# A change to a kernel

A Trainium2 kernel in Tile. Each change is traced through the code before it is run; then its result is given, and at the end why.

## The inputs

From the reference program:

~~~python
D_MODEL = 1024
BATCH = 1
SEQ = 256
DEPTH = 2
N_MIXERS = 2
N_RWKV_LAYERS = (DEPTH + 1) // 2
N_ATTN_LAYERS = DEPTH // 2
RMS_EPS = 1e-6
N_MOD = 6
RWKV_HEAD = 64
RWKV_HEADS = D_MODEL // RWKV_HEAD
D_DECAY_LORA = 64
D_AAA_LORA = 64
D_GATE_LORA = 128
RWKV_GN_EPS = 64e-5
N_DIRS = 2
N_SHIFT_MIX = 6
ATTN_GROUPS = ((128, 1), (512, 4), (2048, 16))
N_GROUPS = len(ATTN_GROUPS)
ATTN_HEADS = 8
ATTN_HEAD_DIM = D_MODEL // ATTN_HEADS
QKV_WIDTH = N_GROUPS * 3 * ATTN_HEADS * ATTN_HEAD_DIM
Q_BLOCK = 64
NEG_INF = -1e30
N_EXPERT_GROUPS = 4
EXPERTS_PER_GROUP = 8
TOP_K_INNER = 2
D_EXPERT = D_MODEL // 4
GRID_W = 64
CTX_LEN = 256
N_MIXERS_2 = 3
N_MOD_2 = 9
NORM_EPS = 1e-6
D_FF = 2816
FFT_GROUPS = 8
FFT_GROUP_W = D_MODEL // FFT_GROUPS
RET_HEADS = D_MODEL // 256
RET_DK = D_MODEL // RET_HEADS
RET_DV = 2 * RET_DK
RET_HK = RET_HEADS * RET_DK
RET_HV = RET_HEADS * RET_DV
RET_CHUNK = 128
ROPE_BASE = 10000.0
ROPE_FREQS = RET_DK // 4
S5_GROUP = 16
S5_STATE = 64
def setup_inputs(seed=0):
    out = dict(first_inputs(seed))
    for name, value in second_inputs(seed + 1).items():
        if name != "x":
            out[name + "_2"] = value
    return out
def setup_inputs(seed=0):
    import zlib
    import numpy as np
    out = dict(_drawn_inputs(seed))
    spreads = {}
    factors = {'norm_tm_g': 4.731,
     'rw_w1': 2.727,
     'rw_w2': 2.856,
     'rw_ln_w': 7.3,
     'rw_ln_b': 31.014,
     'moe_router_g_b': 34.595,
     'moe_router_e_b': 34.355,
     'final_g': 2.745,
     'norm_g_2': 5.314,
     'final_norm_g_2': 8.622,
     'norm_cm_g': 7.6}
    for name, (base, spread) in spreads.items():
        noise = np.random.default_rng([zlib.crc32(name.encode()), seed]).standard_normal(out[name].shape)
        drawn = base * np.exp(spread * noise) if base else spread * noise
        out[name] = jnp.asarray(drawn.astype(out[name].dtype))
    for name, factor in factors.items():
        out[name] = (out[name] * factor).astype(out[name].dtype)
    return out
~~~

## The kernel

This version passes the check below. Parts that the changes do not touch are left out, as marked.

~~~python
import math
from contextlib import ExitStack, contextmanager, nullcontext
import numpy as np
import concourse.bass as bass
from concourse import mybir
F32 = mybir.dt.float32
F32R = mybir.dt.float32r
I32 = mybir.dt.int32
AF = mybir.ActivationFunctionType
OP = mybir.AluOpType
AX = mybir.AxisListType
PSUM = bass.MemoryType.PSUM
P = 128
EPS = 1e-6
def f32(ap):
    return ap.bitcast(F32)
LOADED, STREAMED, NARROW = 16, 48, 8
class Pool:
    def __init__(self, pool, bufs, small):
        self.pool, self.bufs, self.small, self.sizes = pool, bufs, small, {}
    def tile(self, shape, dtype, name, bufs=None):
        n = math.prod(shape[1:])
        m = -(-n // 8) * 8 if self.small else -(-n // 64) * 64
        b = self.bufs if bufs is None else bufs
        if self.small and m >= 512 and name not in self.sizes:
            self.align()
        self.sizes[name] = max(self.sizes.get(name, 0), b * m)
        if n == m:
            return self.pool.tile(shape, dtype, name=name, bufs=b)
        t = self.pool.tile([P, m], dtype, name=name, bufs=b)[:, :n]
        if len(shape) > 2:
            axes = "abcdef"[:len(shape) - 1]
            t = t.rearrange(f"p ({' '.join(axes)}) -> p {' '.join(axes)}", **dict(zip(axes[1:], shape[2:])))
        return t
    def align(self):
        rest = -sum(self.sizes.values()) % 64
        if rest:
            self.tile([P, rest], F32, f"rest{len(self.sizes)}", 1)
@contextmanager
def sbuf(tc, name, bufs, small=False, side=None, **how):
    with tc.tile_pool(name=name, bufs=bufs, **how, **({"side": side} if side else {})) as p:
        q = Pool(p, bufs, small)
        yield q
        if not side:
            q.small = True
            q.align()
class Kern:
    def __init__(self, tc, ins, ctx):
        self.tc, self.nc, self.ins = tc, tc.nc, ins
        nc = self.nc
        ent = ctx.enter_context
        self.const = ent(sbuf(tc, reuse_waits="tile", name="const", small=True, bufs=1))
        self.raw = ent(sbuf(tc, reuse_waits="tile", name="raw", bufs=3))
        self.sm = ent(sbuf(tc, reuse_waits="tile", name="sm", small=True, bufs=2))
        self.nw = ent(sbuf(tc, reuse_waits="tile", name="nw", bufs=2))
        self.mp = ent(tc.tile_pool(reuse_waits="tile", name="mp", bufs=1, space=PSUM))
        self.const.pool.tile([P, 32], F32, name="first")
        self.ident = self.const.tile([P, P], F32, name="ident")
        nc.sync.dma_start(self.ident, ins["ident"])
# ... lines 60 to 65 stand in the diff
        return self.pv[:, o:o + n]
# ... lines 67 to 73 stand in the diff
            with self.tc.issue_after(self.last[1].ins):
                d = self.nc.sync.dma_start(t, src)
        else:
            d = self.nc.sync.dma_start(t, src)
        self.last = (self.nc.cur_bb, d)
        return t
    @contextmanager
    def space(self, kb):
        with sbuf(self.tc, reuse_waits="tile", name="space", bufs=1) as p:
            p.tile([P, kb * 256], F32, name="space")
            yield
    def load_ahead(self, slots):
        for s in slots:
            self.ahead[s] = self.slot(*s)
    @contextmanager
    def splitting(self, bufs=2):
        outer = self.spl
        with sbuf(self.tc, reuse_waits="tile", name="spl", bufs=bufs) as self.spl:
            yield
        self.spl = outer
    def split_slot(self, raw, pieces=4, at=LOADED):
        n = raw.shape[1]
        w = self.spl.tile([P, 2 * n + 64], F32R, name="w")
        wh, wl = w[:, at:at + n], w[:, at + n:at + 2 * n]
        for i in [j + h for h in range(pieces // 2) for j in range(0, pieces, pieces // 2)] or [0]:
            c = slice(i * n // pieces, (i + 1) * n // pieces)
            self.split_to(wh[:, c], wl[:, c], raw[:, c])
        return wh, wl
    def mm3(self, out, lh, ll, rh, rl, start, stop):
        mm = self.nc.tensor.matmul
        mm(out, lh, rh, start=start, stop=False)
        mm(out, lh, rl, start=False, stop=False)
        mm(out, ll, rh, start=False, stop=stop)
    def split_to(self, hi, lo, src):
        self.nc.scalar.copy(hi, src)
        self.nc.vector.tensor_sub(lo, src, f32(hi))
    def rsqrt_small(self, pool, src, scale, bias, n, name):
        nc = self.nc
        x = pool.tile([P, n], F32, name=name + "x")
        y = pool.tile([P, n], F32, name=name + "y")
        a = pool.tile([P, n], F32, name=name + "a")
        nc.vector.tensor_scalar(x, src, scale, bias, op0=OP.mult, op1=OP.add)
        self.newton(y, x, a)
        return y
    def newton(self, y, x, a):
        v = self.nc.vector
        v.tensor_scalar(y.bitcast(I32), x.bitcast(I32), -0.5, 1597463007.0, op0=OP.mult, op1=OP.add)
        for _ in range(3):
            v.tensor_mul(a, y, y)
            v.scalar_tensor_tensor(a, a, -0.5, x, op0=OP.mult, op1=OP.mult)
            i = v.scalar_tensor_tensor(y, a, 1.5, y, op0=OP.add, op1=OP.mult)
        return i
    def square_sums(self, ss, x, T, n=8, g=None, pool=None):
        nc = self.nc
        nt = T // P
        w = 512 // T
        acc = (pool or self.nw).tile([P, w, T], F32, name="acc", bufs=1)
        for k in range(0, n, w):
            sq = self.nw.tile([P, w, T], F32, name="sq") if k else acc
            if g is None:
                nc.scalar.activation(sq, x[:, k:k + w], AF.Square)
            else:
                for i in range(w):
                    nc.scalar.activation(sq[:, i], x[:, k + i], AF.Square, scale=g[:, k + i:k + i + 1])
            if k:
                nc.vector.tensor_add(acc, acc, sq)
        for t in range(nt):
            for i in range(w):
                nc.tensor.matmul(ss[:, :, t], acc[:, i, t * P:(t + 1) * P], self.ones[:, :2],
                                 start=(t == 0 and i == 0), stop=(t == nt - 1 and i == w - 1))
    def spread(self, rb, r, n):
        nc = self.nc
        dg = self.nw.tile([P, n, P], F32, name="sq")
        self.known = nc.vector.tensor_mul(dg, self.ident[:, None].to_broadcast([P, n, P]), r[:, :, None].to_broadcast([P, n, P]))
        nc.tensor.matmul(rb, self.ones, dg.rearrange("p t s -> p (t s)"), start=True, stop=True)
    def rms(self, pp, x, T, n=8, scale=1.0 / 1024, name="mps"):
        ss = pp.tile([P, 2, T // P], F32, name=name)
        self.square_sums(ss, x, T, n)
        return self.rsqrt_small(self.sm, ss[:, 0], scale, EPS, T // P, "rs")
    def rstd(self, pp, x, T, n=8, scale=1.0 / 1024, name="mps"):
# ... lines 154 to 157 left out
    def latenorm(self, pool, x, gs, sh, first=None):
# ... lines 159 to 162 left out
        if first is not None:
# ... lines 164 to 172 left out
    def laterstd(self, pool, x, first=None, rows=True):
        nc, sm = self.nc, self.sm
        n = 1 if first is None else 2
# ... lines 176 to 190 left out
        with self.tc.high_priority(offset=-400):
            for k in range(0 if first is None else 8):
                nc.vector.scalar_tensor_tensor(x[:, k], x[:, k], first[:, k:k + 1], ps[:, 0], op0=OP.mult, op1=OP.mult)
        return rb
    def modnorm(self, wp, x, T, mods, out_h=None, out_l=None, out_f=None, names=("nt", "nu"), pp=None, pname="mps", soon=0):
        nc = self.nc
        with self.tc.high_priority(offset=soon):
            rb = self.rstd(pp or self.mp, x, T, name=pname)
        for k in range(8):
            t = wp.tile([P, T], F32, name=names[0], bufs=2)
            nc.vector.tensor_mul(t, x[:, k], rb)
            u = out_f[:, k] if out_f is not None else wp.tile([P, T], F32, name=names[1], bufs=2)
# ... lines 203 to 208 left out
            if out_h is not None:
                nc.scalar.copy(out_h[:, k], u)
                (nc.gpsimd if k % 3 else nc.vector).tensor_sub(out_l[:, k], u, f32(out_h[:, k]))
    def ffn(self, x, T, mods, gates, s_in, s_out, first=None, pair=None, meanwhile=None):
        tc = self.tc
        with ExitStack() as ctx:
            rb = None
            ap = ctx.enter_context(sbuf(tc, reuse_waits="tile", name="ffa", bufs=1))
            ctx.enter_context(self.space(13 if T == 256 else 15))
            wp = ctx.enter_context(sbuf(tc, reuse_waits="tile", name="ffw", bufs=2))
            pp = ctx.enter_context(tc.tile_pool(reuse_waits="tile", name="ffp", bufs=2, space=PSUM))
# ... lines 220 to 225 left out
            for i, _ in enumerate(self.ffn_steps(x, T, uh, ul, gates, s_in, s_out, wp, pp, rb)):
# ... lines 227 to 229 left out
    def beside(self):
        with self.tc.tile_pool(reuse_waits="tile", name="fip", bufs=1, space=PSUM) as pp:
            self.banks = [(self.mp, "mps"), (pp, "fps")]
            yield
# ... lines 234 to 237 left out
    def narrow(self, raw, ps, nk, rh, rl):
        for n in range(2 * nk):
            if n % 4 == 0:
                wh, wl = self.split_slot(raw[:, n * P:(n + 4) * P], 1, NARROW)
# ... lines 242 to 247 left out
    def ffn_steps(self, x, T, uh, ul, gates, s_in, s_out, wp, pp, rb=None, narrow=False):
        nc = self.nc
        late = rb
        def hidden(j, i, hh, hl):
            nonlocal rb, late
            raw = self.slot(s_in, j * 2 + i)
            if narrow:
                ab = self.bank()
                pa, pb = ab[:, 0], ab[:, 1]
                self.narrow(raw, ab, 8, uh, ul)
            else:
                ab = pp.tile([P, 2, 512], F32, name="ab")
                pa, pb = ab[:, 0, :T], ab[:, 1, :T]
                wh, wl = self.split_slot(raw, at=LOADED if T == 256 else 0)
# ... lines 262 to 268 left out
            if late:
                rb, late = late(), None
            wq, names = (self.nw, ("sq", "sq")) if narrow else (wp, ("sg", "hf"))
            sg = wq.tile([P, T], F32, name=names[0])
            if rb is None:
# ... lines 274 to 285 left out
        def outward(j, hh, hl):
            raw = self.slot(s_out, j)
            if narrow:
                for m in range(0, 8, 2):
                    po = self.bank()
                    self.narrow(raw[:, m * 2 * P:(m * 2 + 4) * P], po, 2, hh, hl)
                    self.gated(x[:, m:m + 2], po, gates[0][:, m:m + 2])
                return
            outs.append((*self.split_slot(raw, at=LOADED if T == 256 else 0), hh, hl))
# ... lines 295 to 299 left out
            if j != 9:
                outs.clear()
# ... lines 302 to 335 left out
    K, M = w.shape
# ... lines 337 to 346 left out
def mods_prepare(K):
    nc = K.nc
    K.pv = K.const.tile([P, K.npv], F32, name="pv")
# ... lines 350 to 352 left out
    K.early = ExitStack()
    K.cst = K.early.enter_context(sbuf(K.tc, name="cs", bufs=1, side="right")).tile([P, 2, 8, 32], F32, name="cst")
# ... lines 355 to 358 left out
    K.mod1 = K.const.tile([P, 96], F32, name="mod1")
    K.mod2 = K.const.tile([P, 2, 144], F32, name="mod2")
def mods_block(K, stream, cb, which):
    for _ in mods_steps(K, stream, cb, which):
        pass
def mods_steps(K, stream, cb, which):
    nc = K.nc
    ps = K.mp.tile([P, 512], F32, name="mps")
    for k in range(8):
        raw = K.slot(stream, cb * 8 + k)
        for j in range(4):
            nc.tensor.matmul(ps[32 * j:32 * j + 32], K.cst[:, which, k], raw[:, j * 512:(j + 1) * 512],
# ... lines 371 to 387 left out
    K.nc.vector.scalar_tensor_tensor(t, sc, 1.0, g, op0=OP.add, op1=OP.mult)
# ... lines 389 to 393 left out
def attention(K, mx, pp, xn, s_qkv, fill):
# ... lines 395 to 397 left out
    with sbuf(tc, reuse_waits="tile", name="at1", bufs=1) as ap, sbuf(tc, name="at2", small=True, bufs=2) as wp:
# ... lines 399 to 402 left out
        for hp in range(4):
            qk = wp.tile([P, 12, 256], F32, name="qk")
            for s in range(6):
                with tc.issue_after(K.known.ins) if hp == 0 and s == 1 else nullcontext():
                    wh, wl = K.split_slot(K.slot(s_qkv, hp * 9 + s))
                pj = [pp.tile([P, 256], F32, name="pj") for _ in range(2)]
# ... lines 409 to 419 left out
            for s in range(3):
                wh, wl = K.split_slot(K.slot(s_qkv, hp * 9 + 6 + s), at=STREAMED)
# ... lines 422 to 430 left out
            for hl in range(2):
# ... lines 432 to 456 left out
                fill(h)
    return oh, ol
def attention_out(K, x, o, gate, s_o):
    with K.splitting(), K.tc.tile_pool(reuse_waits="tile", name="aop", bufs=2, space=PSUM) as pp:
        out_proj(K, pp, x, gate, s_o, *o, 8)
def out_proj(K, pp, x, gate, stream, oh, ol, nk, base=0, name="pj"):
    sl = [None]
    for m in range(8):
        ps = pp.tile([P, x.shape[2]], F32, name=name)
        for k in range(nk):
            u = m * nk + k
            if sl[0] != u // 16:
                sl = [u // 16, *K.split_slot(K.slot(stream, base + u // 16))]
# ... lines 470 to 479 left out
def lay_qkv(w):
    w = np.asarray(w)
    out = []
    for hp in range(4):
        ms = [(g * 3 + j) * 8 + hp * 2 + hl for hl in range(2) for j in range(2) for g in range(3)]
        out.append(units(w, [(k, m) for m in ms for k in range(8)]))
        cs = np.concatenate([np.arange(P) + ((g * 3 + 2) * 8 + hp * 2 + hl) * P for hl in range(2) for g in range(3)])
        out.append(lay_moving(w, cs))
# ... lines 488 to 499 left out
def rwkv(K, mx, norm, fill):
    nc, tc = K.nc, K.tc
    with sbuf(tc, reuse_waits="tile", name="rw1", bufs=1) as ap:
# ... lines 503 to 523 left out
        with K.splitting(), sbuf(tc, reuse_waits="tile", name="rwh", bufs=1) as hp:
# ... lines 525 to 528 left out
            project(K, t, hn, fill)
        with sbuf(tc, reuse_waits="tile", name="rw2", bufs=1) as wp, sbuf(tc, name="rw3", bufs=2) as dp, \
                tc.tile_pool(reuse_waits="tile", name="rwp", bufs=1, space=PSUM) as pp:
            for j0 in range(0, 8, NP):
                for d in range(2):
                    batch(K, t, wp, dp, pp, d, j0, fill)
    return t.v
def rwkv_out(K, x, o, gate):
    nc, tc = K.nc, K.tc
    with K.splitting(), sbuf(tc, reuse_waits="tile", name="rwo", bufs=1) as op, tc.tile_pool(name="rwq", bufs=2, space=PSUM) as pp:
# ... lines 539 to 551 left out
    K.nc.scalar.activation(dst, src, AF.Tanh, scale=0.5)
    K.nc.gpsimd.tensor_scalar(dst, dst, 0.5, 0.5, op0=OP.mult, op1=OP.add)
def project(K, t, hn, fill):
    nc, tc = K.nc, K.tc
    mm = nc.tensor.matmul
    with sbuf(tc, reuse_waits="tile", name="rx1", bufs=1) as ap, sbuf(tc, name="rx2", bufs=2) as wp, \
            tc.tile_pool(reuse_waits="tile", name="rxp", bufs=2, space=PSUM) as pp:
# ... lines 559 to 574 left out
        def lin(w, ms):
            fill(1)
            ps = [pp.tile([P, 256], F32, name="rxps", bufs=4) for _ in ms]
# ... lines 578 to 583 left out
        for s in range(4):
            w = K.split_slot(K.slot("rw_w_k", s))
# ... lines 586 to 589 left out
        wl = K.split_slot(K.slot("rw_l1", 0))
# ... lines 591 to 595 left out
        for s in range(4):
            w = K.split_slot(K.slot("rw_w_r", s))
# ... lines 598 to 600 left out
        for s in range(4):
            wh, wl = K.split_slot(K.slot("rw_w_v", s), at=STREAMED)
# ... lines 603 to 615 left out
        for z, ps in enumerate(lin(K.split_slot(K.slot("rw_l1", 1)), (0, 1))):
# ... lines 617 to 645 left out
def batch(K, t, wp, dp, pp, d, j0, fill):
# ... lines 647 to 723 left out
    for j in range(NP):
        ps = [pp.tile([P, 4, P], F32, name="gr", bufs=2) for _ in range(2)]
# ... lines 726 to 745 left out
    for i in range(12):
        for g in steps:
            next(g, None)
# ... lines 749 to 753 left out
    at = lambda c: slice(c, NB, 4)
# ... lines 755 to 795 left out
    fill(16)
# ... lines 797 to 840 left out
        x = prod(No, ZT)
        yield
        X = tmp("g")
        nc.scalar.copy(X, x)
        dz = prod(X, Z)
        yield
        Z1 = dp.tile(sh, F32, name=f"Z{j}")
        v.tensor_add(Z1, Z, dz)
        Z = Z1
    out[j] = Z
def finish(K, t, wp, dp, pp, d, j0, Y, bs):
    nc = K.nc
    v = nc.vector
    J = slice(j0, j0 + NP)
    sh = [P, NB, 64]
    st = dp.tile([P, 4, NB], F32, name="gst")
    v.tensor_reduce(st[:, 0], Y, AX.X, OP.add)
    v.tensor_scalar(st[:, 0], st[:, 0], 1.0 / 64, None, op0=OP.mult)
    v.tensor_sub(Y, Y, st[:, 0, :, None].to_broadcast(sh))
    sq = wp.tile(sh, F32, name="z")
    nc.scalar.activation(sq, Y, AF.Square)
    v.tensor_reduce(st[:, 1], sq, AX.X, OP.add)
    v.tensor_scalar(st[:, 1], st[:, 1], 1.0 / 64, 64e-5, op0=OP.mult, op1=OP.add)
    K.newton(st[:, 2], st[:, 1], st[:, 3])
    v.tensor_mul(Y, Y, st[:, 2, :, None].to_broadcast(sh))
    ln = dp.tile([P, 2, NP, 64], F32, name="ln", bufs=1)
    nc.sync.dma_start(ln, K.ins["rw_ln"][:, :, J])
    Y4 = Y.rearrange("p (j c) v -> p j c v", j=NP)
    s4 = [P, NP, 4, 64]
    v.tensor_mul(Y4, Y4, ln[:, 0, :, None].to_broadcast(s4))
    v.tensor_add(Y4, Y4, ln[:, 1, :, None].to_broadcast(s4))
    nc.gpsimd.tensor_mul(sq.rearrange("p (j c) v -> p j c v", j=NP), t.v[:, J], bs[:, :, :, None].to_broadcast(s4))
    v.tensor_add(Y, Y, sq)
    g2 = dp.tile([P, 2, NP * 64], F32, name="g2", bufs=1)
    nc.sync.dma_start(g2, K.ins["rw_g2"][d * 8 // NP + j0 // NP])
    gp = pp.tile([P, 4, NP * 64], F32, name="ch", bufs=1)
    for c in range(4):
        for p in range(2):
            nc.tensor.matmul(gp[64 - 64 * p:128 - 64 * p, c], t.hg[:, d, c * 64:c * 64 + 64], g2[:, p],
                             start=True, stop=True)
    gv = gp.rearrange("p c (j v) -> p j c v", j=NP)
    if d == 0:
        t.y0 = dp.tile(sh, F32, name="y0", bufs=1)
        v.tensor_mul(t.y0.rearrange("p (j c) v -> p j c v", j=NP), Y4, gv)
    else:
        v.tensor_mul(Y4, Y4, gv)
        v.tensor_add(t.v[:, J].rearrange("p j c v -> p (j c) v"), t.y0, Y)
def head_cols():
    c = np.arange(1024).reshape(8, 2, 64)
    return np.concatenate([c[:, 0].ravel(), c[:, 1].ravel()])
def lay_rw_l1(w1, a1, g1):
    cat = lambda a: np.concatenate([np.asarray(a)[0], np.asarray(a)[1]], 1)
    return lay_lin(np.concatenate([cat(w1), cat(a1), cat(g1)], 1))
def lay_rw_l2(w):
    return np.asarray(w).reshape(P, 1024)
def lay_rw_g2(g2):
    a = np.asarray(g2).reshape(2, P, 8 // NP, NP, 2, 64).transpose(0, 2, 1, 4, 3, 5)
    return np.ascontiguousarray(a.reshape(16 // NP, P, 2, NP * 64))
def lay_rw_ln(w, b):
    a = np.stack([np.asarray(w), np.asarray(b)]).reshape(2, 8, 2, 64)
    return np.ascontiguousarray(np.repeat(a[:, :, ::-1].transpose(2, 0, 1, 3), 64, axis=0))
def rw_const():
    s = np.arange(P)[:, None]
    t = np.arange(P)[None]
    same = s // 64 == t // 64
    f = -math.exp(-0.5)
    tri = [(s <= t) & same, (s < t) & same, (s > t) & same, (s >= t) & same, (s > t) & same, (s < t) & same]
    a = [f * m for m in tri]
    s, t = np.arange(P)[:, None] % 64, np.arange(64)[None]
    g = [s < t, s <= t, s < t, s > t, s >= t, s > t]
    ones = (np.arange(P)[:, None] // 64 == np.arange(2)[None])
    out = np.zeros((P, 1160), np.float32)
    v = np.concatenate(a + g + [ones], 1)
    out[:, :v.shape[1]] = v
    return out
def rw_masks():
    s, t = np.arange(P)[:, None] % 64, np.arange(64)[None]
    b = lambda n: (s // n == t // n)
    m = [b(8), b(16) & ~b(8), b(32) & ~b(16), ~b(32), s == t]
    return np.ascontiguousarray(np.stack(m, 1)).astype(np.float32)
# ... lines 921 to 941 stand in the diff
        rt = ap.tile([P, 2], F32, name="rt")
        rw = ap.tile([P, 8, 36], F32, name="rw")
        nc.sync.dma_start(rw, K.ins["router"][layer])
        mc = ap.tile([P, 2 * P + 2 * 32 + 36 + 4], F32, name="mc")
        nc.sync.dma_start(mc, K.ins["moe_const"][layer])
        tri, iota, desc = mc[:, :P], mc[:, P:P + 32], mc[:, P + 32:P + 40]
        bias, sel4 = mc[:, P + 40:P + 76], mc[:, P + 76:P + 80]
# ... lines 949 to 955 stand in the diff
        nc.vector.tensor_mul(rs, rw, sh[:, :, None].to_broadcast([P, 8, 36]))
        nc.vector.tensor_mul(rw, rw, gs[:, :, None].to_broadcast([P, 8, 36]))
        ps = K.mp.tile([P, 36], F32, name="mps")
        for k in range(8):
            mm(ps, K.ones, rs[:, k], start=(k == 0), stop=(k == 7))
        nc.vector.tensor_add(bt, ps, bias)
        early = ExitStack()
        with tc.tile_pool(reuse_waits="tile", name="mop", bufs=1, space=PSUM) as pp, sbuf(tc, reuse_waits="tile", name="mo2", small=True, bufs=1) as wp:
            ps = pp.tile([P, 2, 36], F32, name="lp")
            ss = pp.tile([P, 2, 2], F32, name="ss")
            before()
            xs = mx.tile([P, 8, 256], F32, name="m0")
            nc.gpsimd.tensor_copy(xs, x)
            lg = wp.tile([P, 2, 36], F32, name="lg")
            with tc.high_priority(offset=SOON):
                for k in range(8):
                    for t in range(2):
                        mm(ps[:, t], x[:, k, t * P:(t + 1) * P], rw[:, k], start=(k + t == 0), stop=(k == 7 and t == 1))
                K.square_sums(ss, x, 256)
                r = K.rsqrt_small(K.sm, ss[:, 0], 1.0 / 1024, EPS, 2, "rs")
                nc.vector.tensor_copy(rt, r)
            for t in range(2):
                nc.vector.scalar_tensor_tensor(lg[:, t], ps[:, t], r[:, t:t + 1], bt, op0=OP.mult, op1=OP.add)
            gp = early.enter_context(sbuf(tc, reuse_waits="tile", name="mrt", bufs=1, side="right"))
# ... lines 980 to 986 stand in the diff
                loaded[6 + i] = slot(6 + i, b[:, i])
        over = ap.tile([P, 8], F32, name="over")
        more = ap.tile([P, 1], I32, name="more")
        nc.vector.tensor_scalar(over, iota[:, :8], float(CAP), flag, op0=OP.mult, op1=OP.is_lt)
        nc.vector.tensor_reduce(flag, over[:, 1:], AX.X, OP.add)
        nc.vector.tensor_copy(more, flag)
        dt = mx if layer else ap
        moe_round(K, dt, x, mods, gate, slot, pos, gts, iota, sel4, fill, between, (early, gp, tokens))
        fill(99)
        if after:
            after()
        K.load_ahead(ahead)
        with tc.issue_after(K.last[1].ins):
            n = nc.values_load(more[0:1, 0:1], min_val=0, max_val=7)
        with tc.If(n > 0):
            with tc.For_i(0, n):
                nc.vector.tensor_scalar(pos, pos, -float(CAP), None, op0=OP.add)
                early = ExitStack()
                gp = early.enter_context(sbuf(tc, reuse_waits="tile", name="mrt", bufs=1, side="right"))
                with tc.tile_pool(reuse_waits="tile", name="mop", bufs=2, space=PSUM) as pp:
                    tokens = rows(K, gp, pp, xs, rt)
                moe_round(K, dt, x, mods, gate, slot, pos, gts, iota, sel4, lambda n: None, lambda b: None, (early, gp, tokens))
def first_max(K, wp, v, desc, name):
    nc = K.nc
    _, a, b, n = sh = list(v.shape)
    m = wp.tile([P, a, b, 1], F32, name=name + "m", bufs=1)
    oh = wp.tile(sh, F32, name=name + "o", bufs=1)
    k = wp.tile([P, a, b, 1], F32, name=name + "k", bufs=1)
    nc.vector.tensor_reduce(m[:, :, :, 0], v, AX.X, OP.max)
    nc.vector.tensor_tensor(oh, v, m.to_broadcast(sh), op=OP.is_ge)
    nc.vector.tensor_mul(oh, oh, desc[:, None, None, 8 - n:].to_broadcast(sh))
    nc.vector.tensor_reduce(k[:, :, :, 0], oh, AX.X, OP.max)
    nc.vector.tensor_tensor(oh, oh, k.to_broadcast(sh), op=OP.is_equal)
    return m, oh
def route(K, wp, lg, desc, pos, gts, pp, tri, flag):
    nc = K.nc
    mm = nc.tensor.matmul
    def tile(shape, name):
        return wp.tile(shape, F32, name=name, bufs=1)
    e = lg[:, :, 4:].rearrange("p t (g e) -> p t g e", g=4)
    v4 = [P, 2, 4, 8]
    m1, o1 = first_max(K, wp, e, desc, "r1")
    gm, goh = first_max(K, wp, lg[:, :, None, :4], desc, "rg")
    e2 = tile(v4, "e2")
    nc.vector.scalar_tensor_tensor(e2, o1, -1e30, e, op0=OP.mult, op1=OP.add)
    m2, o2 = first_max(K, wp, e2, desc, "r2")
    A = tile(v4, "rA")
    gohb = goh[:, :, 0, :, None].to_broadcast(v4)
    nc.vector.tensor_add(A, o1, o2)
    nc.vector.tensor_mul(A, A, gohb)
    ps = pp.tile([P, 3, 32], F32, name="ss")
    a = A.rearrange("p t g e -> p t (g e)")
    mm(ps[:, 0], tri, a[:, 0], start=True, stop=False)
    mm(ps[:, 1], K.ones, a[:, 0], start=False, stop=False)
    mm(ps[:, 1], tri, a[:, 1], start=False, stop=False)
    mm(ps[:, 2], K.ones, a[:, 0], start=False, stop=False)
    mm(ps[:, 2], K.ones, a[:, 1], start=False, stop=True)
    nc.vector.scalar_tensor_tensor(pos, ps[:, :2], 1.0, a, op0=OP.add, op1=OP.mult)
    nc.vector.tensor_scalar(pos, pos, -1.0, None, op0=OP.add)
    nc.vector.tensor_reduce(flag, ps[:, 2], AX.X, OP.max)
    ge = tile([P, 2, 4], "ge")
    nc.vector.tensor_sub(ge, lg[:, :, :4], gm[:, :, 0].to_broadcast([P, 2, 4]))
    nc.scalar.activation(ge, ge, AF.Exp)
    pg = tile([P, 2, 1], "pg")
    nc.vector.tensor_reduce(pg, ge, AX.X, OP.add)
    nc.vector.reciprocal(pg, pg)
    w1 = tile([P, 2, 4, 1], "w1")
    w2 = tile([P, 2, 4, 1], "w2")
    nc.vector.tensor_sub(w2, m2, m1)
    nc.scalar.activation(w2, w2, AF.Exp)
    nc.vector.tensor_scalar(w1, w2, 1.0, None, op0=OP.add)
    nc.vector.reciprocal(w1, w1)
    nc.vector.tensor_mul(w1[:, :, :, 0], w1[:, :, :, 0], pg.to_broadcast([P, 2, 4]))
    nc.vector.tensor_mul(w2, w2, w1)
    nc.vector.tensor_mul(o1, o1, w1.to_broadcast(v4))
    nc.vector.tensor_mul(o2, o2, w2.to_broadcast(v4))
    nc.vector.tensor_add(o1, o1, o2)
    nc.vector.tensor_mul(gts.rearrange("p t (g e) -> p t g e", g=4), gohb, o1)
def rows(K, ap, pp, x, rt):
    nc = K.nc
    th = ap.tile([P, 2, 1024], F32R, name="th")
    tl = ap.tile([P, 2, 1024], F32R, name="tl")
    for t in range(2):
        for q in range(2):
            pt = pp.tile([P, 4, P], F32, name="tp", bufs=2)
            for k in range(4):
                nc.tensor.transpose(pt[:, k], x[:, q * 4 + k, t * P:(t + 1) * P], K.ident)
            c = slice(q * 512, (q + 1) * 512)
            pt = pt.rearrange("p k f -> p (k f)")
            nc.scalar.activation(th[:, t, c], pt, AF.Copy, scale=rt[:, t:t + 1])
            nc.vector.scalar_tensor_tensor(tl[:, t, c], pt, rt[:, t:t + 1], f32(th[:, t, c]), op0=OP.mult, op1=OP.subtract)
    return th, tl
def moe_round(K, dt, x, mods, gate, slot, pos, gts, iota, sel4, fill, between, tokens):
    nc, tc = K.nc, K.tc
    mm = nc.tensor.matmul
    early, gp, tokens = tokens
    with sbuf(tc, reuse_waits="tile", name="mr1", small=True, bufs=1) as ap:
        DT = dt.tile([P, 8 * 256 + 64], F32R, name="m1")[:, STREAMED:STREAMED + 8 * 256].rearrange("p (q t) -> p q t", q=8)
        XT = [ap.tile([P, 8, 16 * CAP], F32, name="XTa")]
        between(ap.tile([P, 2, 2048], F32, name="XTb"))
        XT.append(ap.tile([P, 8, 16 * CAP], F32, name="XTb"))
        gsl = ap.tile([P, 8], F32, name="gsl")
        with tc.tile_pool(reuse_waits="tile", name="moh", bufs=2, space=PSUM) as hp:
            with tc.tile_pool(reuse_waits="tile", name="mog", bufs=2, space=PSUM) as pp, early:
                phs = gather(K, gp, pp, hp, tokens, mods, pos, gts, iota, sel4, slot, DT, XT, gsl, fill)
            with sbuf(tc, reuse_waits="tile", name="mr2", bufs=2) as wp:
                experts(K, wp, hp, x, gate, slot, phs, DT, XT, gsl, fill)
def gate_up(K, hp, slot, XT, q, fill):
    ph = hp.tile([P, 512], F32, name="ph")
    for k in range(8):
        raw = slot(q * 12 + k)
        for j in range(4):
            e = q * 4 + j
            m = K.nc.tensor.matmul(ph[32 * j:32 * j + 32], XT[e // 16][:, k, e % 16 * CAP:(e % 16 + 1) * CAP],
                                   raw[:, j * 512:(j + 1) * 512], start=(k == 0), stop=(k == 7))
        if k % 2:
            fill(FILL[q][k // 2])
    return ph, m
def gather(K, ap, pp, hp, tokens, mods, pos, gts, iota, sel4, slot, DT, XT, gsl, fill):
# ... lines 1106 to 1110 left out
    for n0, n in ((0, 8), (8, 8), (16, 16)):
# ... lines 1112 to 1115 left out
        for k in range(8):
# ... lines 1117 to 1122 left out
            to, g, b = XT[n0 // 16][:, k, n0 % 16 * CAP:(n0 % 16 + n) * CAP], gain[:, k:k + 1], shift[:, k:k + 1]
            if k % 2:
                nc.scalar.activation(to, ps, AF.Identity, scale=g, bias=b)
            else:
                nc.vector.tensor_scalar(to, ps, g, b, op0=OP.mult, op1=OP.add)
        if n0 == 0:
            (ph0, first), (ph1, _) = (gate_up(K, hp, slot, XT, q, fill) for q in range(2))
# ... lines 1130 to 1145 left out
def experts(K, wp, hp, x, gate, slot, phs, DT, XT, gsl, fill):
    nc, tc = K.nc, K.tc
    mm = nc.tensor.matmul
    with tc.tile_pool(reuse_waits="tile", name="moe", bufs=1, space=PSUM) as pp, sbuf(tc, reuse_waits="tile", name="mor", bufs=2) as yp:
        ys = []
        for q in range(8):
            ph = phs[q] if q < 2 else gate_up(K, hp, slot, XT, q, fill)[0]
# ... lines 1153 to 1160 left out
            py = pp.tile([P, 1024], F32, name="py")
            for f in range(2):
                for n in range(2):
                    raw = slot(q * 12 + 8 + f * 2 + n)
                    for j in range(4):
                        mm(py[32 * j:32 * j + 32, n * 512:(n + 1) * 512], hT[:, f, 32 * j:32 * j + 32],
                           raw[:, j * 512:(j + 1) * 512], start=(f == 0), stop=(f == 1))
# ... lines 1168 to 1171 left out
            ys.append((yh, yl))
            fill(FILL[q][4])
# ... lines 1174 to 1202 left out
def fourier(K, x, mods, gate, s_o, dh, dl):
    tc = K.tc
    with K.space(40), sbuf(tc, reuse_waits="tile", name="fou", bufs=1) as up, sbuf(tc, name="fo2", bufs=4) as wp, \
            tc.tile_pool(reuse_waits="tile", name="fop", bufs=7, space=PSUM) as pp:
        uh, ul = K.latenorm(up, x, *mods)
        got = []
        def late():
# ... lines 1210 to 1217 left out
        for g in range(8):
            ah = wp.tile([P, 2, 256], F32R, name="ah")
            al = wp.tile([P, 2, 256], F32R, name="al")
            ch, tk = fourier_group(K, g, uh, ul, ah, al, dh, dl, late)
            ch(pp.tile([P, 2, 256], F32, name="fa"))
            tokens.append(tk)
            if g > 4:
                tokens.pop(0)(pp.tile([P, 2, 256], F32, name="fa"))
# ... lines 1226 to 1229 left out
def dft(K, ap, pool=None):
    raw = K.slot("dft", 0, pool)
    n = raw.shape[1]
    d = ap.tile([P, 2 * n + 64], F32R, name="d")
    d = [d[:, STREAMED + i * n:STREAMED + i * n + n] for i in range(2)]
    for i in range(5):
        c = slice(i * 256, (i + 1) * 256)
        K.split_to(d[0][:, c], d[1][:, c], raw[:, c])
    return d
def fourier_group(K, g, uh, ul, ah, al, dh, dl, late=None):
    def channels(ps):
# ... lines 1241 to 1243 left out
        if late is None:
            K.split_to(ah, al, ps)
            return
        r = late()[0]
# ... lines 1248 to 1250 left out
    def tokens(ps):
# ... lines 1252 to 1256 left out
        if late is not None:
            K.nc.vector.tensor_add(ps[:, 0, :1], ps[:, 0, :1], late()[1][:, g:g + 1])
        K.split_to(uh[:, g, :256], ul[:, g, :256], ps[:, 0])
    return channels, tokens
def fourier_steps(K, x, uh, ul, gate, s_o, ap, dp):
# ... lines 1262 to 1268 left out
    for s in range(4):
        ps = K.bank()
        wh, wl = K.split_slot(K.slot(s_o, s))
# ... lines 1272 to 1291 left out
def retention(K, x, up, xn, gate, s_in, s_out, rc, rope, lg):
# ... lines 1293 to 1295 left out
    with sbuf(tc, reuse_waits="tile", name="re1", bufs=1) as ap, sbuf(tc, name="re2", bufs=2) as wp:
        of = ap.tile([P, 16, 256], F32, name="of")
        with tc.tile_pool(reuse_waits="tile", name="rep", bufs=2, space=PSUM) as pp, tc.tile_pool(name="ren", bufs=1, space=PSUM) as pn:
            for h in range(4):
                W = wp.tile([P, 4, 256], F32, name="W", bufs=1)
                W2 = wp.tile([P, 4, 256], F32, name="rpt", bufs=1)
                with tc.high_priority(offset=-200):
# ... lines 1303 to 1309 left out
                vs = [wp.tile([P, 4, 256], F32, name="rv", bufs=3) for _ in range(2)]
# ... lines 1311 to 1337 left out
                w = [K.split_slot(K.slot(s_in, h * 6 + s), at=STREAMED if s else LOADED) for s in range(3)]
# ... lines 1339 to 1349 left out
                qk(K.split_slot(K.slot(s_in, h * 6 + 3)), q, slice(0, 256))
                sg = wp.tile([P, 4, 256], F32, name="rsg", bufs=1)
                for s in range(2):
                    wh, wl = K.split_slot(K.slot(s_in, h * 6 + 4 + s))
# ... lines 1354 to 1409 left out
def lay_ret_in(w):
    w = np.asarray(w)
    out = []
    for h in range(4):
        def qk(m0):
            return units(w, [(k, m0 + m) for m in range(2) for k in range(8)])
        out.append(qk(8 + h * 2))
        out.append(lay_moving(w, 2048 + h * 512 + np.arange(512)))
        out.append(qk(h * 2))
        out.append(units(w, [(k, 32 + h * 4 + m) for m in range(4) for k in range(8)]))
# ... lines 1420 to 1440 left out
def body(tc, ins, out):
    with ExitStack() as ctx:
        K = Kern(tc, ins, ctx)
        nc = K.nc
        K.pvo, o = {}, 0
# ... lines 1446 to 1448 left out
        K.npv = o
# ... lines 1450 to 1463 left out
        def norm(x, T, mods, **outs):
            with sbuf(tc, reuse_waits="tile", name="nl", bufs=2) as wp:
# ... lines 1466 to 1469 left out
        def gates2(layer, im, f, vs=(0, 1)):
            r = []
            for v in vs:
                t = K.const.tile([P, 8], F32, name=f"ga2{layer}{im}{v}")
                nc.vector.tensor_scalar(t, mod2(v, layer, im), f, None, op0=OP.mult)
                r.append(t)
# ... lines 1476 to 1481 left out
        def fill(n):
            for _ in range(n):
                next(blocks, None)
# ... lines 1485 to 1494 left out
        with ExitStack() as side:
            with sbuf(tc, reuse_waits="tile", name="mx", bufs=1) as mx:
                nc.sync.dma_start(X[:, :, 256:], ins["ctx"])
                o = rwkv(K, mx, lambda h: norm(x, 256, [mods1(0, 0)], out_f=h), fill)
                fill(200)
                K.early.close()
                fia = side.enter_context(sbuf(tc, reuse_waits="tile", name="fia", bufs=1, side="right"))
                steps = side_ffn(0, fia)
                next(steps)
                moe(K, mx, x, lambda: rwkv_out(K, x, o, mod1(0, 2)), mods1(0, 1), mod1(0, 5), 0, "moe0", steps,
                    lambda: u.extend(side_norm(fia, 1, 3)), [("dft", 0), ("qkv", 0), ("qkv", 1)])
            with sbuf(tc, reuse_waits="tile", name="mx", bufs=1) as mx:
                with K.splitting(), K.beside(), sbuf(tc, reuse_waits="tile", name="atu", bufs=1) as up, \
                        tc.tile_pool(reuse_waits="tile", name="atp", bufs=2, space=PSUM) as pp:
# ... lines 1509 to 1511 left out
                    def beside(n):
                        for _ in range(n):
                            next(steps, None)
                    beside(1)
                    norm(x, 256, [mods1(1, 0)], out_h=uh, out_l=ul, pp=pp, pname="po")
                    with tc.high_priority(offset=-300):
                        beside(BESIDE[0])
                    o = attention(K, mx, pp, (uh, ul), "qkv", lambda h: beside(BESIDE[1 + h]))
                    beside(99)
                steps = side_ffn(1, fia)
                next(steps)
# ... lines 1523 to 1534 left out
        with K.splitting(3):
            with sbuf(tc, reuse_waits="tile", name="dft", bufs=1) as dp:
                with tc.high_priority(offset=-2000):
# ... lines 1538 to 1540 left out
            with sbuf(tc, reuse_waits="tile", name="rec", small=True, bufs=1) as rp:
                with tc.high_priority(offset=-1500):
                    rc = decays(K, rp)
                with sbuf(tc, reuse_waits="tile", name="ffu", bufs=1) as up:
# ... lines 1545 to 1547 left out
                with sbuf(tc, reuse_waits="tile", name="mxu", bufs=1) as up:
# ... lines 1549 to 1551 left out
                    for t, m, n in ((slice(256, 512), ms[1], 200), (slice(0, 256), ms[0], 0)):
                        with sbuf(tc, reuse_waits="tile", name="nl", bufs=2) as wp:
# ... lines 1554 to 1561 left out
def lay(a):
# ... lines 1563 to 1572 left out
    pv = [np.concatenate([cols(v.ravel()) for v in vecs[n]], 1) for n, _ in PARAMS if n in vecs]
    pv.append(np.tile(a["ret_decay_logit_2"].reshape(1, 8), (P, 1)))
    w = a["rw_w_rkv"][0]
    d = {
# ... lines 1577 to 1579 left out
        "ctx": tr(a["ctx_2"]),
# ... lines 1581 to 1626 left out
~~~

## The check

Each version is built for the chip and then run in the instruction-level simulator with its race detector on. The run must end, and the outputs must be finite and agree with the reference within bounds. A version can fail by a data race, a semaphore race, a deadlock, NaN or inf, wrong values, a read of memory that it has not written, or a refusal by the build. The simulator fills memory that was never written with NaN and refuses most reads of bytes that still belong to an earlier tile. Tile gives a tile its slot at its first write; tiles of one tag take their slots in the order in which the code first writes them, while other ready work may be reordered; a deadlock over slots is found when the kernel is built. The race detector takes semaphore waits and drains, with what follows from them, as order. Queue order serves between TensorE's matmuls and transposes, except in the row-tile case below; on another engine it does not order a compute instruction's write after an earlier compute instruction's read, whatever the distance. It also counts as data races, when nothing orders them, two engines on one PSUM bank and 32-partition quadrant, reads included; two matmuls from different row tiles of one tiling mode into one bank and quadrant; and two Pool instructions in which different Q7 cores both read or both write the same 16 partitions, the cores being counted from each operand's start partition. A wait on an engine's compute instruction covers its earlier compute instructions. Most reads of SBUF or PSUM bytes last written under another tensor's name are refused, padding included.

## Change 1, to the kernel above

~~~diff
--- before.py
+++ after.py
@@ -60,6 +60,7 @@
         self.ones = self.const.tile([P, P], F32, name="ones")
         nc.vector.memset(self.ones, 1.0)
         self.last = self.spl = None
+        self.ring = []
         self.ahead = {}
     def vec(self, name, n=8):
         o = self.pvo[name]
@@ -67,7 +68,12 @@
     def slot(self, stream, i, pool=None, to=None):
         if (stream, i) in self.ahead:
             return self.ahead.pop((stream, i))
-        t = (pool or self.raw).tile([P, 2048], F32, name="raw") if to is None else to
+        if to is None:
+            if self.ring and not pool:
+                pool = self.ring[0]
+                self.ring.append(self.ring.pop(0))
+            to = (pool or self.raw).tile([P, 2048], F32, name="raw")
+        t = to
         src = self.ins[stream][i]
         t = t[:, :src.shape[1]]
         if self.last and self.last[0] is self.nc.cur_bb:
@@ -921,21 +927,21 @@
 CAP = 32
 SOON = 60
 FRONT = (0, 0, 0, 0, 1, 1)
-FILL = [(0, 0, 0, 0, 1)] + [(1, 1, 1, 1, 1)] * 6 + [(0, 0, 0, 0, 0)]
+FILL = [(0, 1, 0, 1, 1)] + [(1, 1, 1, 1, 0)] * 7
 def moe(K, mx, x, before, mods, gate, layer, s_w, side, after, ahead):
     nc, tc = K.nc, K.tc
     mm = nc.tensor.matmul
     with ExitStack() as ctx:
-        mraw = ctx.enter_context(sbuf(tc, reuse_waits="tile", name="mraw", bufs=6 if side else 9))
-        if side:
-            ctx.enter_context(K.splitting(2))
-            ctx.enter_context(K.beside())
+        mraw = ctx.enter_context(sbuf(tc, reuse_waits="tile", name="mraw", bufs=5))
+        ctx.enter_context(K.splitting(4))
+        ctx.enter_context(K.beside())
+        K.ring = [K.raw, mraw, mraw, K.raw, mraw, mraw, K.raw, mraw]
+        ctx.callback(K.ring.clear)
         ap = ctx.enter_context(sbuf(tc, reuse_waits="tile", name="mo1", small=True, bufs=1))
         loaded = {}
-        def fill(n, late=30):
-            with tc.high_priority(offset=-late):
-                for _ in range(n if side else 0):
-                    next(side, None)
+        def fill(n):
+            for _ in range(n):
+                next(side, None)
         pos = ap.tile([P, 2, 32], F32, name="pos")
         gts = ap.tile([P, 2, 32], F32, name="gts")
         flag = ap.tile([P, 1], F32, name="flag")
@@ -949,7 +955,7 @@
         def slot(i, to=None):
             if i in loaded:
                 return loaded.pop(i)
-            return K.slot(s_w, i, to=to, pool=None if 8 <= i % 12 < 11 and i < 84 and not side else mraw)
+            return K.slot(s_w, i, to=to)
         gs, sh = mods
         rs = K.nw.tile([P, 8, 36], F32, name="sq")
         bt = ap.tile([P, 36], F32, name="bt")
@@ -980,7 +986,7 @@
             tokens = rows(K, gp, pp, x, rt)
             route(K, wp, lg, desc, pos, gts, pp, tri, flag)
         def between(b):
-            for i in range(6 if side else 0):
+            for i in range(6):
                 loaded[i] = slot(i)
                 fill(FRONT[i])
             for i in range(2):
~~~

### Trace

1. The diff, hunk by hunk.
 - `Kern.__init__`: adds an empty list `self.ring`.
 - `Kern.slot`: with `to is None`, no `pool` and a non-empty ring, the pool becomes `ring[0]` and the ring rotates. The tag stays "raw", shape [P, 2048] F32.
 - `FILL`: other counts of side steps per gate_up and expert.
 - `moe` setup: `mraw` goes from 6 (or 9) to 5 buffers, `splitting` from 2 to 4; the ring of eight entries is set and cleared by a callback; `fill` loses its priority offset and its `if side`.
 - inner `slot`: no pool is passed any more.
 - `between`: always loads six.

2. Python legality. `if self.ring and not pool` tests a `Pool`, which defines neither `__len__` nor `__bool__`, so any pool is true. `dft(K, ap, pool)` with a pool given skips the ring. With `to=b[:, i]` the ring does not move and `t = to`. `K.ring.clear` is bound to the list just assigned, and the second `moe` assigns a new list and binds again. These close.

3. Does the ring agree with the buffer counts? The entries are raw, mraw, mraw, raw, mraw, mraw, raw, mraw: three of `K.raw` (bufs=3) and five of `mraw` (bufs=5). A turn of eight calls takes each pool exactly as often as it has slots, so call n+8 meets the slot of call n if tiles die in order. The counts agree.

4. First trips. `before()` runs `rwkv_out`, whose lines are partly left out; any loads it makes through `K.slot` only shift the ring's phase. In `between`, i = 0 to 5 takes six entries, and FRONT = (0,0,0,0,1,1) adds two side steps. Items 6 and 7 go to `XTb` through `to`. If a side step loads one slot, eight entries are taken. Could a ninth load wait on something behind it? The six held tiles are read by `gate_up` at q=0, k=0 to 5, which needs `XT` and not the side stream. So the ninth load waits for k=0 and goes on. No cycle appears in the printed lines; lines 1106 to 1110 and 1112 to 1115 are left out.

5. A middle trip, q=3: `slot(36+k)` for eight tiles, with FILL[3] = (1,1,1,1,0), so one side step after each odd k. Each raw tile is read by four matmuls or by the splits of `narrow`, then dies. The `issue_after` in `K.slot` keeps the sync loads in code order, which is also the order of each tag. The last trip, q=7, loads 84 to 95 the same way and `fill(99)` drains the side generator. No unread tile has to outlive the following turn here.

6. Space. `mraw` loses one 8192-byte buffer against the 6 of the side case. `splitting` gains two buffers; `narrow` calls `split_slot(raw[:, n * P:(n + 4) * P], 1, NARROW)` with n = 512, so w is 1088 floats, 4352 bytes, and two are 8704 bytes. Net growth is 512 bytes. The total cannot be formed, because many pools are left out. PSUM banks do not change in the side case.

7. Could `next(side, None)` meet None now that `if side` is gone? Layer 0 passes `steps`, a generator already advanced. For layer 1, `steps = side_ffn(1, fia)` and `next(steps)` precede the call; the call itself is left out. Nothing printed shows a None.

8. Removing `high_priority(offset=-late)` moves only scheduling order. Tile still draws dependencies by access, so no unordered access follows from it.

9. Which other callers reach `K.slot` while the ring is full? After `fill(99)` and `after()`, still inside the `with ExitStack() as ctx`, stands `K.load_ahead(ahead)`. It runs `self.ahead[s] = self.slot(*s)` with neither pool nor `to`. For layer 0 the list is `[("dft", 0), ("qkv", 0), ("qkv", 1)]`. In the passing code these three took `self.raw`, which has three buffers and belongs to the whole kernel. Now they take three consecutive ring entries.

10. Does some phase put all three in `K.raw`? The triples of consecutive entries, with their count of `mraw`: positions 0-2 have 2, 1-3 have 2, 2-4 have 2, 3-5 have 2, 4-6 have 2, 5-7 have 2, 6-7-0 have 1, 7-0-1 have 2. Every phase puts at least one ahead tile in `mraw`. The unseen number of loads before it cannot change that.

11. Is the ring cleared before that? `ctx.callback(K.ring.clear)` runs only when ctx unwinds, after `load_ahead` and after the `If` block. So the suspicion stays open.

12. Who reads these tiles? `K.slot` returns `self.ahead.pop((stream, i))`. `qkv` 0 and 1 are read by `K.split_slot(K.slot(s_qkv, hp * 9 + s))` in `attention`; `dft` 0 is read by `K.split_to(d[0][:, c], d[1][:, c], raw[:, c])` in `dft`. `attention` is called after `moe` has returned and `mraw` has closed. The uses of `dft` stand in left-out lines, and none is inside this `moe`.

13. What takes over the bytes? After `moe`, the code closes `mx` and opens `mx` again, `K.splitting()` with two w tiles of (4096 + 64) * 4 = 16640 bytes each, `atu` with `uh` and `ul`, then `at1` and `at2`. These are left-side pools, and 40 KiB of `mraw` has been returned to that side, so the first of them, `mx` and the w tiles, are laid over it.

14. How does this end? A tile's release depends on all its accessors, and releases are generated after the whole trace. The release of an ahead tile in `mraw` therefore waits for the split in `attention` or for `dft`. That split writes a new w, or `d`, in a pool opened after `mraw` closed. If the new tile, or one its order depends on, lies on the ahead tile's bytes, it waits for the release while the release waits for the split: a cycle that the build finds. If instead the pool's end did not wait for later readers, w would overwrite the bytes and the read would be refused as another tile's data.

15. The overflow loop, briefly. Its rounds call `slot` through the ring while the three ahead tiles hold slots of `raw` and `mraw`. Formerly, in the side case, the loop used only `mraw` and the ahead tiles only `K.raw`. Now the loop has five free slots between two tags; with slots taken from the free pool each tag keeps at least one, so this alone need not stop.

16. Weighing. The ring's counts, the side order and the small space growth close. The fault certain in every phase is that `load_ahead` takes at least one tile from `mraw`, which closes before its reader. Since a release follows all accessors, a slot deadlock at build is the likeliest form. A refused read of overwritten bytes comes next, and a builder's refusal of a tile from a closed pool after that; the exact addresses cannot be formed.

Verdict before the run: it deadlocks (chance of passing: 5 in 100).

### Result

The version deadlocked.

~~~text
DeadlockException: Deadlock detected!
Tile gs2101_26241 (needed by I-26242, InstTensorScalarPtr from kernel.py::394) is waiting for a slot of tag 'gs2101' (without tag= or offset=, a tile's tag is its name) of pool 'const' (bufs=1); all of that tag's slots are held by gs2101_24427.
Tile raw_11002 (needed by I-10886, BassTileConditionalBlock from kernel.py::1007) is waiting for a slot of tag 'raw' (without tag= or offset=, a tile's tag is its name) of pool 'raw' (bufs=3); only 1 of that tag's slots is held (by raw_10866), but this control-flow block can't start until as many are free as its body uses.
If the tiles on a line above must be live at the same time, raise bufs= for their tag or give some of them another tag.
  line 1628, in kernel: with tile.TileContext(nc) as tc:
~~~

## Trying a fix

The second line of the message names the fault. Counting down from the last hunk, line 1007 is `with tc.If(n > 0):`. Its body calls `moe_round`, whose loads now rotate through the ring and so use all three slots of `raw` (bufs=3). The block cannot start until three are free, but raw_10866 holds one. Just before the block, `K.load_ahead(ahead)` also draws from the ring; by step 10 most phases put one of its three tiles in `K.raw` and two in `mraw`. raw_10866 is likely that one: its reader comes after the block, so neither can go first. Step 15 dismissed this, taking one free slot as enough. The `mraw` tiles would block likewise. The gs2101 line is likely a consequence. The ring assignment set it off. A repair must keep ahead tiles and overflow loads in separate pools, and ahead tiles out of `mraw`, which closes first.

~~~diff
--- before.py
+++ after.py
@@ -1002,5 +1002,7 @@
         if after:
             after()
+        K.ring.clear()
         K.load_ahead(ahead)
+        K.ring.append(mraw)
         with tc.issue_after(K.last[1].ins):
             n = nc.values_load(more[0:1, 0:1], min_val=0, max_val=7)
~~~

With the ring empty, the ahead tiles go to `K.raw`, whose three slots suffice for layer 0's three. With only `mraw` in it, the conditional block uses that pool's five slots, whose earlier tiles end with the main round. The main round keeps its eight-entry ring. The callback clears the same list. What remains is a fault behind this one, as in the left-out call for layer 1. Chance of passing: 77 in 100.

The patched version passed the check.

The pass bears out the cause and the separation of ahead tiles from overflow loads; the patched version was not run on a chip. It does not show whether the overflow loop was entered. The patch leaves the `const` pool as it was, so the `gs2101` wait was no second fault. The "must" in the try is too strict: separate pools are one way to leave the block its slots, and whether an ahead tile could lie in `mraw` was not tested. The patch cures the fault for the check. It gives up the overflow loop's rotation over both pools, leaving it five `mraw` slots; the main round keeps the ring.

## Why change 1 failed

The deciding rule is the message's: a control-flow block "can't start until as many are free as its body uses", so a tile whose read has to come after the block may hold none of the slots that its body needs. Before the change, with a side stream, the pools were apart: the inner `slot` passed `mraw`, and `load_ahead` used `K.raw`.

On a chip. The build stops while the instructions are being ordered, so no program exists and nothing reaches a chip.

The trace in hindsight. Right outcome, but by a wrong cause. Steps 9 and 11 led to it: the ring is live at `load_ahead`. Step 15 met the real place, but its conclusion "so this alone need not stop" is false: one free slot in each tag is not enough for the block. Step 16 rests the outcome on `mraw` closing before its reader; the message shows instead a slot of pool 'raw' held while the block waits to start. Step 14's cycle over the bytes of the closed `mraw` was a guess and stays open, since the patched version puts no ahead tile there. Step 10's counts hold, and the single slot held in `raw` fits them.

To carry over. When a change routes loads through a shared rotation of pools, count what the body of each control-flow block takes from every tag, at most the tag's buffers, and check that the tag's buffers, less those held by tiles read only after the block, still cover that count.
